# A change to a kernel

A Trainium2 kernel in raw Bass. Each change is traced through the code before it is run; then its result is given, and at the end why.

## The inputs

From the reference program:

~~~python
D_MODEL = 1024
BATCH = 1
SEQ = 1024
DEPTH = 1
CHUNK = 64
POOL_WIDTH = D_MODEL // 2
POOL_WINDOWS = (2, 4, 8, 16)
N_POOL_GROUPS = len(POOL_WINDOWS)
POOL_GROUP = POOL_WIDTH // N_POOL_GROUPS
ATTN_WIDTH = D_MODEL - POOL_WIDTH
HEAD_DIM = 64
N_HEADS = ATTN_WIDTH // HEAD_DIM
Q_BLOCK = 128
IN_WIDTH = POOL_WIDTH + 3 * ATTN_WIDTH + N_HEADS
N_EXPERTS = 32
TOP_K = 4
D_EXPERT = D_MODEL
SWIGLU_LIMIT = 7.0
SWIGLU_ALPHA = 1.702
EXPERT_BLOCK = 128
RMS_EPS = 1e-5
kernel_name = 'hybrid_pool_fox_moe_block'
_drawn_inputs = setup_inputs
def setup_inputs(seed: int = 0) -> dict:
    key = jax.random.key(seed)
    ks = jax.random.split(key, 16)
    f32 = jnp.float32
    L = DEPTH
    def nrm(k, shape, scale):
        return jax.random.normal(k, shape, f32) * scale
    return {
        'x': nrm(ks[0], (BATCH, SEQ, D_MODEL), 1.0),
        'g_mix': 1.0 + nrm(ks[1], (L, D_MODEL), 0.05),
        'w_in': nrm(ks[2], (L, D_MODEL, IN_WIDTH), D_MODEL ** -0.5),
        'b_forget': 2.0 + nrm(ks[3], (L, N_HEADS), 0.5),
        'w_pool': nrm(ks[4], (L, N_POOL_GROUPS, POOL_GROUP, POOL_GROUP), POOL_GROUP ** -0.5),
        'pool_scale': 1.0 + nrm(ks[5], (L, POOL_WIDTH), 0.1),
        'w_out': nrm(ks[6], (L, D_MODEL, D_MODEL), D_MODEL ** -0.5),
        'g_ffn': 1.0 + nrm(ks[7], (L, D_MODEL), 0.05),
        'w_router': nrm(ks[8], (L, D_MODEL, N_EXPERTS), D_MODEL ** -0.5),
        'b_router': nrm(ks[9], (L, N_EXPERTS), 0.01),
        'w_up': nrm(ks[10], (L, N_EXPERTS, D_MODEL, 2 * D_EXPERT), D_MODEL ** -0.5),
        'b_up': nrm(ks[11], (L, N_EXPERTS, 2 * D_EXPERT), 0.01),
        'w_down': nrm(ks[12], (L, N_EXPERTS, D_EXPERT, D_MODEL), D_EXPERT ** -0.5),
        'b_down': nrm(ks[13], (L, N_EXPERTS, D_MODEL), 0.01),
        'g_final': 1.0 + nrm(ks[14], (D_MODEL,), 0.05),
    }
def setup_inputs(seed=0):
    import zlib
    import numpy as np
    out = dict(_drawn_inputs(seed))
    spreads = {}
    factors = {'b_up': 8.0, 'b_down': 8.0}
    for name, (base, spread) in spreads.items():
        noise = np.random.default_rng([zlib.crc32(name.encode()), seed]).standard_normal(out[name].shape)
        drawn = base * np.exp(spread * noise) if base else spread * noise
        out[name] = __import__('jax').numpy.asarray(drawn.astype(out[name].dtype))
    for name, factor in factors.items():
        out[name] = (out[name] * factor).astype(out[name].dtype)
    return out
~~~

## The kernel

This version passes the check below. Parts that the changes do not touch are left out, as marked.

~~~python
from contextlib import ExitStack, nullcontext
import numpy as np
import concourse.bass as bass
from concourse import mybir
F32 = mybir.dt.float32
F32R = mybir.dt.float32r
BF16 = mybir.dt.bfloat16
I32 = mybir.dt.int32
U32 = mybir.dt.uint32
ALU = mybir.AluOpType
ACT = mybir.ActivationFunctionType
AX = mybir.AxisListType
P = 128
D = 1024
S = 1024
KT = D // P
# ... lines 17 to 29 left out
CW = 512
NCH = 6
# ... lines 32 to 34 left out
WIDTHS = (128, 136, 152, SLOTS)
NCLS = len(WIDTHS)
# ... lines 37 to 42 stand in the diff
    def take(self, name, shape, dt, at=None):
        size = 1
        for n in shape[1:]:
            size *= n
        size *= 2 if dt == BF16 else 4
        off = self.at if at is None else at
        if at is None:
            self.at += (size + 31) // 32 * 32
            assert self.at <= self.end, (name, self.at, self.end)
        return self.nc.alloc_sbuf_tensor_at(name, shape, dt, offset=off)
def build(nc, x, g_mix, w_in, b_forget, w_pool, pool_scale, w_out, g_ffn, w_router, b_router,
          w_up, b_up, w_down, b_down, g_final, ident_in, out):
    ctx = ExitStack()
    with ctx:
        def sem(name):
            return ctx.enter_context(nc.semaphore(name))
# ... lines 59 to 68 left out
        raw = [keep.take(f"weights{i}", [P, KT, CW], F32) for i in range(NCH)]
        raw_r = [keep.take(f"weights{i}_r", [P, KT, CW], F32R, at=raw_at + 4 * KT * CW * i) for i in range(NCH)]
# ... lines 71 to 82 left out
        psum = [ps[:, i * 512:(i + 1) * 512] for i in range(8)]
        psum2 = [ps[:, i * 1024:(i + 1) * 1024] for i in range(4)]
        s_raw = [sem(f"chunk_landed{i}") for i in range(NCH)]
        s_pd = sem("item_chunk_used")
# ... lines 87 to 90 left out
            return w[0, bass.ds(e, 1), :, c0:c0 + CW].rearrange("e (k p) n -> p (e k) n", p=P)
        def narrow_chunk(e, c):
# ... lines 93 to 98 stand in the diff
        w_out0 = w_out[0]
        pro_chunks = [cols(w_in0, PW + 2 * AW), cols(w_in0, 0), cols(w_in0, PW), cols(w_in0, PW + AW),
# ... lines 101 to 161 left out
        W_SLOT, HI_SLOT = (0, 2, 0, 2), (1, 3, 1, 3)
# ... lines 163 to 202 left out
        with nc.Block() as block:
            def w_round(act, c, q):
# ... lines 205 to 208 left out
                act.activation(quarter(raw_r[HI_SLOT[c]], q), quarter(raw[W_SLOT[c]], q), ACT.Copy).then_inc(s_va, 1)
            def w_rest(dve, c, q):
                dve.wait_ge(s_va, 4 * c + q + 1)
                dve.tensor_tensor(quarter(raw_r[W_SLOT[c]], q), quarter(raw[W_SLOT[c]], q),
                                  quarter(raw_r[HI_SLOT[c]], q).bitcast(F32), ALU.subtract).then_inc(s_vb, 1)
            def h_round(act, i):
                for b in range(2):
                    act.wait_ge(s_tr, 2 * i + b + 1)
                    act.activation(hT_r[:, 4 * b:4 * b + 4, i * P:(i + 1) * P],
                                   psum[4 + b][:].rearrange("p (k t) -> p k t", k=4), ACT.Copy).then_inc(s_hh, 1)
            def h_take_rest(dve, i):
                for b in range(2):
                    dve.wait_ge(s_hh, 2 * i + b + 1)
                    k, tok = slice(4 * b, 4 * b + 4), slice(i * P, (i + 1) * P)
                    dve.tensor_tensor(h_rest[:, k, tok], psum[4 + b][:].rearrange("p (k t) -> p k t", k=4),
                                      hT_r[:, k, tok].bitcast(F32), ALU.subtract).then_inc(s_hl, 1)
# ... lines 225 to 239 left out
            def _(sp):
# ... lines 241 to 244 left out
                for i in range(2, NT):
# ... lines 246 to 249 left out
                    if i == 3:
                        sp.dma_start(raw[W_SLOT[1]][:], pro_chunks[1]).then_inc(s_wi[1], 16)
# ... lines 252 to 259 left out
                sp.dma_start(raw[W_SLOT[2]][:], pro_chunks[2]).then_inc(s_wi[2], 16)
                sp.wait_ge(s_g, N_Q)
                sp.dma_start(raw[W_SLOT[3]][:], pro_chunks[3]).then_inc(s_wi[3], 16)
                for n in range(N_Q, GRP):
                    store(sp, n)
                    if n == N_Q + 12:
                        for slot in range(2):
                            sp.wait_ge(s_st[slot], stored_before(N_Q + slot + 4))
# ... lines 268 to 273 left out
            def _(pool):
# ... lines 275 to 293 left out
                for slot in range(4):
                    pool.wait_ge(s_st[slot], stored_before(8))
                for head in range(2):
                    load_v(pool, head, head)
            def evac(eng, n):
# ... lines 299 to 308 left out
                if n % 2 == 0:
                    eng.activation(dst, psum[n % 4][:], ACT.Copy).then_inc(s_ge[0], 1)
# ... lines 311 to 391 left out
            def _(dve):
# ... lines 393 to 440 left out
                for g in range(NG):
# ... lines 442 to 447 left out
                    src, w = u, 1
                    for lev in range(g + 1):
# ... lines 450 to 457 left out
                        src, w = dst, 2 * w
# ... lines 459 to 485 left out
            def _(pe):
# ... lines 487 to 513 left out
                def v_group(i):
# ... lines 515 to 517 left out
                    w, rest = raw_r[HI_SLOT[0]], raw_r[W_SLOT[0]]
# ... lines 519 to 565 left out
                for n in range(N_U, GRP):
# ... lines 567 to 570 left out
                    w, rest, f = raw_r[HI_SLOT[c]], raw_r[W_SLOT[c]], slice(t * P, (t + 1) * P)
# ... lines 572 to 627 left out
        def banks(n):
# ... lines 629 to 641 left out
        with nc.Block() as block:
# ... lines 643 to 660 left out
            def evac_pt(eng, j, n, parity):
                for tb, k0, blocks in banks(n):
# ... lines 663 to 667 left out
                    src = psum[5 + parity][:, 0:blocks * P].rearrange("p (k t) -> p k t", t=P)
# ... lines 669 to 673 left out
            def _(act):
# ... lines 675 to 689 left out
                with act.Fori(0, NH // 2) as j:
                    for n in range(QT):
# ... lines 692 to 698 left out
                        if n == 5:
                            act.wait_ge(s_mc, 32)
                            act.activation(yp_hi[:, bass.ds(j, 1), :], ypool[:, bass.ds(j, 1), :], ACT.Copy).then_inc(s_oh, 1)
                        if n in (9, 13):
# ... lines 703 to 705 left out
                            act.activation(raw_r[half][:, q, :], raw[4 + half][:, q, :], ACT.Copy).then_inc(s_oh, 1)
                round_y(NH // 2 - 1, INNER)
            @block.vector
            def _(dve):
                dve.sem_inc(s_E[1], 1)
                dve.sem_inc(s_yl[OUTER], 1)
                dve.sem_inc(s_yl[INNER], 1)
                dve.sem_inc(s_Oy, 1)
# ... lines 714 to 727 left out
                def rest_y(j, part):
                    dve.wait_ge(s_yh[part], j + 1)
                    dve.tensor_tensor(four_tiles(ya_lo, j, part), psum[5 + part][:].rearrange("p (a b t) -> p a b t", a=2, b=2),
                                      four_tiles(ya_hi, j, part).bitcast(F32), ALU.subtract).then_inc(s_yl[part], 1)
                for n in (0, 1, 2):
                    neg_max(0, n)
                with dve.Fori(0, NH // 2) as j:
                    for n in range(QT):
# ... lines 736 to 749 left out
                        if n == 7:
                            dve.wait_ge(s_oh, 3 * j + 1)
                            dve.tensor_tensor(yp_lo[:, bass.ds(j, 1), :], ypool[:, bass.ds(j, 1), :],
                                              yp_hi[:, bass.ds(j, 1), :].bitcast(F32), ALU.subtract).then_inc(s_ol, 1)
                        if n in (11, 15):
# ... lines 755 to 757 left out
                            dve.tensor_tensor(raw_r[4 + half][:, q, :], raw[4 + half][:, q, :],
                                              raw_r[half][:, q, :].bitcast(F32), ALU.subtract).then_inc(s_ol, 1)
# ... lines 760 to 763 left out
            def _(pe):
                pe.sem_inc(s_T, 6)
                pe.sem_inc(s_O, 4)
# ... lines 767 to 896 left out
        tb_r = m.take("bias_table", [P, 2 * D], F32R)
# ... lines 898 to 910 left out
        part = m.take("last_part", [NE, ITEMS], F32)
# ... lines 912 to 915 left out
        N_CLS, N_ROW = 6, 21
        m = phase()
# ... lines 918 to 926 stand in the diff
        sg_at = m.at
        sg = m.take("glu_sigmoid", [P, 4, SLOTS], F32)
# ... lines 929 to 932 left out
        sgr = m.take("sigmoid_rows", [P, 512], F32, at=sg_at)
# ... lines 934 to 939 left out
        wh = [m.take(f"w_rounded{i}", [P, 2 * D], F32R, at=whi_at + 8 * D * i if i < 4 else WH4_AT) for i in range(5)]
# ... lines 941 to 952 left out
        selu = m.take("expert_select_up", [P, P], F32R)
# ... lines 954 to 968 left out
        BLK = (P, SLOTS - P)
# ... lines 970 to 977 left out
        s_xe = [sem("xg_even_done"), sem("xg_odd_done")]
# ... lines 979 to 984 left out
        s_hf = sem("hidden_done")
        s_ua = sem("w_up_rounded")
# ... lines 987 to 993 stand in the diff
        s_uh = sem("hidden_r_done")
        s_ul = sem("hidden_rest_done")
# ... lines 996 to 998 left out
        s_bs = sem("expert_selects_done")
# ... lines 1000 to 1009 left out
        with nc.Block() as block:
# ... lines 1011 to 1025 left out
            def x_evac(eng, i, parity, blocks=2):
                for r in range(parity, 4, 2):
                    eng.wait_ge(s_xt, 4 * i + r + 1)
                    for b in range(blocks):
                        dst = xg[:, 2 * r:2 * r + 2, b * P:b * P + BLK[b]]
                        src = psum[4 + r][:, 2 * b * P:2 * (b + 1) * P].rearrange("p (k t) -> p k t", k=2)[:, :, 0:BLK[b]]
                        if parity == 0:
                            last = eng.activation(dst, src, ACT.Copy)
                        else:
                            last = eng.tensor_copy(dst, src)
                    last.then_inc(s_xe[parity], 1)
            @block.sync
            def _(sp):
# ... lines 1039 to 1052 left out
                for c in range(NCH):
# ... lines 1054 to 1056 left out
                    sp.dma_start(rows_of(raw[c], 2 if c < 4 else 4), narrow_chunk(e0, c)).then_inc(s_raw[c], 16)
                def next_chunks(i, narrow):
                    e = sp.value_load(tab[0:1, bass.ds(i + 1, 1)], min_val=0, max_val=NE - 1)
                    for c in range(NCH):
                        sp.wait_ge(s_pd, i * NCH + (c + 1))
                        if narrow:
                            sp.dma_start(rows_of(raw[c], 2 if c < 4 else 4), narrow_chunk(e, c)).then_inc(s_raw[c], 16)
                        else:
                            sp.dma_start(raw[c][:], item_chunk(e, c)).then_inc(s_raw[c], 16)
# ... lines 1066 to 1071 left out
                for i in range(NT):
                    if i % 4 == 0:
                        sp.wait_ge(s_pd, last * NCH + (1 + i // 4))
                    sp.dma_start(ac[i][:], acc_d[i * P:(i + 1) * P, :]).then_inc(s_fl[i // 4], 16)
                sp.wait_ge(s_pd, last * NCH + 3)
# ... lines 1077 to 1081 left out
            def _(pool):
# ... lines 1083 to 1130 left out
                pool.sem_inc(s_sd, 1)
# ... lines 1132 to 1139 left out
                with pool.Fori(0, n_items - 1) as i:
# ... lines 1141 to 1149 left out
                    pool.sem_inc(s_sd, 1)
                pool.wait_ge(s_cur, n_items + 1)
                pool.wait_ge(s_pd, last * NCH + 3)
# ... lines 1153 to 1165 left out
            def _(act):
                def root(i):
# ... lines 1168 to 1172 left out
                    act.activation(tiny[:, 4:5], tiny[:, 3:4], ACT.Sqrt, bias=epsb[:], scale=1.0 / D).then_inc(s_xs, 1)
                def h2_t(i, b):
# ... lines 1175 to 1177 left out
                    act.activation(h2t[i % 2][:, 4 * b:4 * b + 4, :], psum[4 + b][:].rearrange("p (k t) -> p k t", k=4),
                                   ACT.Copy).then_inc(s_te, 1)
                def h2_rows(i):
                    act.wait_ge(s_xi, i + 1)
                    act.activation(h2r[i % 4][:], h2r[i % 4][:], ACT.Copy, scale=rst2[:, i:i + 1]).then_inc(s_h2, 1)
# ... lines 1183 to 1199 left out
                for i in range(NT):
                    last = act.activation(gall[:, i, :], ex[:, i, :], ACT.Copy, scale=gsum[:, i, 1:2])
# ... lines 1202 to 1205 left out
                act.activation(tb_r[:, 0:D], bst[:, 0:D], ACT.Copy).then_inc(s_bh, 1)
                act.activation(tb_r[0:2 * NE, D:], bst[0:2 * NE, D:], ACT.Identity, bias=one[0:2 * NE, :]).then_inc(s_bh, 1)
                act.activation(tb_r[2 * NE:, D:], bst[2 * NE:, D:], ACT.Copy).then_inc(s_bh, 1)
                act.sem_inc(s_eva, 2)
                act.sem_inc(s_ye, 1)
# ... lines 1211 to 1213 left out
                def round_weights(i, c):
                    act.wait_ge(s_raw[c], 16 * i + 16)
                    for q in range(4):
                        act.activation(quarter(whi[c - 4], q), quarter(raw[c], q), ACT.Copy).then_inc(s_wa, 1)
                def round_hidden(i, part):
                    act.wait_ge(s_hf, 2 * i + part + 2)
                    act.activation(uh[:, 4 * part:4 * part + 4, :], hid[:, 4 * part:4 * part + 4, 0:P], ACT.Copy).then_inc(s_uh, 1)
# ... lines 1221 to 1226 left out
                def y_rest(item):
                    act.wait_ge(s_rd, 2 * item + 2)
                    for j in range(4):
                        q = slice(32 * j, 32 * j + 32)
                        last = act.activation(yr[1][0:32, 256 * j:256 * j + 256], psum[1][q, 0:256], ACT.Copy, scale=gc[q, 1:2])
                    return last
                def y_evac(i, w):
# ... lines 1234 to 1236 left out
                    for c in (4, 5):
                        act.wait_ge(s_pd, i * NCH + (c + 1))
                        for q in range(2):
                            last = act.activation(yr[0][:, (c - 4) * 512 + q * 256:(c - 4) * 512 + q * 256 + 256],
                                                  psum[2 * (c % 2)][:, q * 256:q * 256 + 256], ACT.Copy, scale=gc[:, 0:1])
                            if q == 0:
# ... lines 1243 to 1264 stand in the diff
                def select_down(i):
                    e = act.value_load(tab[0:1, bass.ds(i, 1)], min_val=0, max_val=NE - 1)
                    act.activation(selx[:], pme[:, bass.ds(e, 1)].to_broadcast([P, P]), ACT.Copy).then_inc(s_bs, 1)
                def sigmoid_rows(i, part):
                    if part == 0:
                        act.wait_ge(s_up, 5 * i + 2)
                    else:
                        act.wait_ge(s_pd, i * NCH + 4)
                    act.wait_ge(s_hf, 2 * i + part + 1)
                    act.activation(sgr[:], psum[part][:], ACT.Sigmoid, scale=ALPHA).then_inc(s_sg, 1)
                def hidden_round(i, part):
                    act.wait_ge(s_up, 5 * i + part + 4)
                    act.activation(uh[:, 4 * part:4 * part + 4, :], psum[6 + part][:].rearrange("p (k t) -> p k t", k=4),
                                   ACT.Copy).then_inc(s_uh, 1)
                def y_narrow(i):
                    act.wait_ge(s_sd, i + 1)
                    act.wait_ge(s_cur, i + 2)
                    for half in range(2):
                        act.wait_ge(s_rd, 2 * i + half + 1)
                        for q in range(2):
                            last = act.activation(yr[0][:, half * 512 + q * 256:half * 512 + q * 256 + 256],
                                                  psum[2 * half][:, q * 256:q * 256 + 256], ACT.Copy, scale=gc[:, 0:1])
                            if q == 0:
# ... lines 1288 to 1310 stand in the diff
                def item(i, w, blocks):
                    sigmoids(i, w)
# ... lines 1313 to 1315 left out
                def row_scale(source, j):
# ... lines 1317 to 1321 left out
                    act.activation(fs[:, NT + 2 + j:NT + 3 + j], fs[:, j:j + 1], ACT.Sqrt, bias=epsb[:],
                                   scale=1.0 / D).then_inc(s_fa2, 1)
                x_narrow(0)
# ... lines 1325 to 1332 stand in the diff
                    act.wait_ge(s_fl[i // 4], 64)
                    row_scale(ac[i][:], i)
# ... lines 1335 to 1342 left out
            def _(dve):
                step = [0]
                def done(ins):
                    step[0] += 1
                    ins.then_inc(s_dv, 1)
# ... lines 1348 to 1400 left out
                dve.tensor_tensor(ex[:], lg[:], top8[:, :, 0:1].to_broadcast([P, NT, NE]), ALU.subtract).then_inc(s_gl, 1)
                items = ioi[0:NE, :]
                count, over, rest = sm[:, 0:1], sm[:, 1:2], sm[:, 2:3]
# ... lines 1404 to 1427 left out
                done(dve.tensor_tensor(ina[:], ina[:], inb[:], ALU.subtract))
# ... lines 1429 to 1431 left out
                dve.scalar_tensor_tensor(out=row2[:, 1, :], in0=items, scalar=st[:, NCLS - 1:NCLS], in1=ina[:, NCLS - 1, :],
                                         op0=ALU.subtract, op1=ALU.mult)
                dve.tensor_scalar(row2[:, 0, :], tsum[:], ecol[:], None, ALU.mult)
                done(dve.tensor_tensor(part[:], tsum[:], ina[:, NCLS - 1, :], ALU.subtract))
# ... lines 1436 to 1438 left out
                done(dve.scalar_tensor_tensor(out=row2[:, 1, :], in0=row2[:, 1, :], scalar=float(SLOTS), in1=tsum[:],
                                              op0=ALU.mult, op1=ALU.subtract))
# ... lines 1441 to 1453 left out
                dve.sem_inc(s_tb, 1)
                def bias_tables():
# ... lines 1456 to 1461 left out
                    for r in (1, 3):
                        rest = slice(r * NE, (r + 1) * NE)
                        dve.tensor_tensor(tb_r[rest, 0:D], bst[rest, 0:D], tb_r[rest, 0:D].bitcast(F32), ALU.subtract)
                    rest = slice(NE, 2 * NE)
                    done(dve.scalar_tensor_tensor(out=tb_r[rest, D:], in0=bst[rest, D:], scalar=1.0,
                                                  in1=tb_r[rest, D:].bitcast(F32), op0=ALU.add, op1=ALU.subtract))
                    dve.sem_inc(s_bt, 1)
                dve.sem_inc(s_cur, 1)
                dve.sem_inc(s_hf, 1)
                dve.memset(gn[:], 0.0).then_inc(s_gn, 1)
                def position_col(i, blocks, steps=2):
                    slots = P if blocks == 1 else SLOTS
                    e = dve.value_load(tab[0:1, bass.ds(i, 1)], min_val=0, max_val=NE - 1)
                    dve.wait_ge(s_ip, i + 1)
                    dve.tensor_scalar(pcol[:].unsqueeze(2), posm[:, :, bass.ds(e, 1)], tbf[:, bass.ds(i, 1)], None,
                                      ALU.subtract).then_inc(s_pc, steps)
# ... lines 1478 to 1497 left out
                def weight_rest(i, c, quarters):
                    for q in quarters:
                        dve.wait_ge(s_wa, 8 * i + 4 * (c - 4) + q + 1)
                        dve.tensor_tensor(quarter(raw_r[c], q), quarter(raw[c], q), quarter(whi[c - 4], q).bitcast(F32),
                                          ALU.subtract).then_inc(s_wb, 1)
                def hidden_rest(i, part):
                    dve.wait_ge(s_uh, 2 * i + part + 1)
                    h = slice(4 * part, 4 * part + 4)
                    dve.tensor_tensor(ul[:, h, :], hid[:, h, 0:P], uh[:, h, :].bitcast(F32), ALU.subtract).then_inc(s_ul, 1)
                def evac(i, w, c, e):
                    dve.wait_ge(s_pd, i * NCH + (c + 1))
# ... lines 1509 to 1527 left out
                def gate_in(i):
                    e = dve.value_load(tab[0:1, bass.ds(i, 1)], min_val=0, max_val=NE - 1)
                    for b in range(2):
                        dve.wait_ge(s_rw[b], 16 * i + 16)
# ... lines 1532 to 1552 stand in the diff
                def lin_rows(i, part):
                    dve.wait_ge(s_up, 5 * i + 1 + 2 * part)
                    dve.tensor_scalar(lnr[:], psum[2 + part][:], LIMIT + 1.0, 1.0 - LIMIT, ALU.min, ALU.max).then_inc(s_evd, 2)
# ... lines 1556 to 1563 left out
                def hidden_t_rest(i, part):
                    dve.wait_ge(s_uh, 2 * i + part + 1)
                    h = slice(4 * part, 4 * part + 4)
                    dve.tensor_tensor(ul[:, h, :], psum[6 + part][:].rearrange("p (k t) -> p k t", k=4),
                                      uh[:, h, :].bitcast(F32), ALU.subtract).then_inc(s_ul, 1)
                def narrow(i, blocks):
                    position_col(i + 1, blocks, 1)
                    dve.wait_ge(s_ix, i + 1)
                    dve.tensor_copy(ixm[:], ixn[:]).then_inc(s_pc, 1)
# ... lines 1573 to 1580 stand in the diff
                    dve.wait_ge(s_gn, 2 * i + 2)
# ... lines 1582 to 1597 stand in the diff
                        piece_rest(i + 1, 0)
                        piece_rest(i + 1, 1)
# ... lines 1600 to 1611 left out
                x_rest(0)
                dve.wait_ge(s_rw[1], 16)
                dve.wait_ge(s_zy, 2)
                dve.wait_ge(s_bs, 1)
                piece_rest(0, 0)
                piece_rest(0, 1)
                def item(i, w, blocks):
# ... lines 1619 to 1622 left out
                    dve.tensor_copy(selx[:], pme[:, bass.ds(e, 1)].to_broadcast([P, P])).then_inc(s_bs, 2)
# ... lines 1624 to 1659 left out
                for half in range(2):
                    dve.wait_ge(s_pd, last * NCH + (half + 5))
# ... lines 1662 to 1667 left out
            def _(pe):
# ... lines 1669 to 1760 left out
                def group(i, w, c):
                    if c == 0:
                        pe.wait_ge(s_eva, 2 * i + 1)
                        pe.wait_ge(s_xe[0], 2 * i + 2)
                        pe.wait_ge(s_xe[1], 2 * i + 2)
# ... lines 1766 to 1769 left out
                    pe.wait_ge(s_raw[c], 16 * i + 16)
                    for t in range(4):
                        o = psum[2 * (c % 2) + t // 2][:, (t % 2) * w:(t % 2 + 1) * w]
                        for k in range(KT):
                            last = pe.matmul(o, raw[c][:, k, t * P:(t + 1) * P], xg[:, k, 0:w],
                                             start=(k == 0), stop=(k == KT - 1))
                    last.then_inc(s_pd, 1)
                def rest_product(i, part):
                    pe.wait_ge(s_hf, 2 * i + part + 2)
                    for k in range(4 * part, 4 * part + 4):
                        for j in range(4):
                            c, n = 4 + j // 2, 256 * (j % 2)
                            last = pe.matmul(psum[1][32 * j:32 * j + 32, 0:256], hid[:, k, P:], raw[c][:, k, n:n + 256],
                                             start=(k == 0), stop=False)
                    if part == 1:
                        for j in range(4):
                            last = pe.matmul(psum[1][32 * j:32 * j + 32, 0:256], selx[:, 0:32].bitcast(F32),
                                             tb_r[:, 256 * j:256 * j + 256].bitcast(F32), start=False, stop=True)
                    last.then_inc(s_rd, 1)
                def split_down(i, w, blocks, x_next):
                    for c in (4, 5):
                        pe.wait_ge(s_raw[c], 16 * i + 16)
                    pe.wait_ge(s_bs, 2 * i + 2)
                    for part in range(2):
# ... lines 1794 to 1797 left out
                        for c in (4, 5):
                            if part == 0:
                                pe.wait_ge(s_evd, 4 * i + c - 1)
                            for k in range(4 * part, 4 * part + 4):
                                if k % 2 == 0:
                                    pe.wait_ge(s_wa, 8 * i + 4 * (c - 4) + k // 2 + 1)
                                if part == 0 and x_next:
                                    x_transpose(k + 4 * (c - 4), blocks)
                                pe.matmul(psum[2 * (c % 2)][:], uh[:, k, :], whi[c - 4][:, k, :], start=(k == 0), stop=False)
                                pe.matmul(psum[2 * (c % 2)][:], ul[:, k, :], whi[c - 4][:, k, :], start=False, stop=False)
                    for c, part in ((4, 0), (5, 0), (4, 1), (5, 1)):
                        o = psum[2 * (c % 2)][:]
                        pe.wait_ge(s_wb, 8 * i + 4 * part + 2 * (c - 3))
                        for k in range(4 * part, 4 * part + 4):
                            pe.matmul(o, uh[:, k, :], raw_r[c][:, k, :], start=False, stop=False)
                        if part == 1:
                            pe.matmul(o, selx[:], tb_r[:, (c - 4) * CW:(c - 3) * CW], start=False, stop=True).then_inc(s_pd, 1)
                def x_narrow(i):
                    for k in range(KT):
                        last = pe.transpose(psum[4 + k // 4][:, k % 4 * P:(k % 4 + 1) * P], rows[0][:, k * P:(k + 1) * P], ident[:])
                        if k % 4 == 3:
                            last.then_inc(s_xt, 2)
# ... lines 1820 to 1889 stand in the diff
                                pe.wait_ge(ready, 2 * i + part + 1)
                            for k in (2 * pair, 2 * pair + 1):
                                for half in range(2):
                                    w = wh[slot][:, k % 2 * D + half * 512:k % 2 * D + half * 512 + 512]
                                    last = pe.matmul(psum[2 * half][:], u[:, k, :], w, start=(u is uh and k == 0), stop=False)
                        last.then_inc(s_fr, 1)
                    def down_rest(pair, half):
                        pe.wait_ge(s_wb, 8 * i + 2 * pair + 2)
                        rest = rows_of(raw_r[4 + pair // 2], 4)
                        for k in (2 * pair, 2 * pair + 1):
                            last = pe.matmul(psum[2 * half][:], uh[:, k, :], rest[:, k % 4, half * 512:half * 512 + 512],
                                             start=False, stop=False)
                        return last
# ... lines 1903 to 1908 left out
                    down_rest(1, 1).then_inc(s_pd, 1)
# ... lines 1910 to 1913 left out
                    pe.wait_ge(s_bs, 2 * i + 2)
                    for half in range(2):
                        last = down_rest(3, half)
                        if half == 1:
                            last.then_inc(s_pd, 1)
                        pe.matmul(psum[2 * half][:], selx[:], tb_r[:, half * 512:half * 512 + 512], start=False,
# ... lines 1920 to 1924 left out
                pe.sem_inc(s_ip, 1)
                pe.wait_ge(s_z, 3)
                index_product(0, 1)
                pe.wait_ge(s_tb, 1)
                ends = class_ends(pe)
# ... lines 1930 to 1936 stand in the diff
                    group(i, w, 0)
                    group(i, w, 1)
# ... lines 1939 to 1967 left out
~~~

## The check

Each version is built for the chip and then run in the instruction-level simulator with its race detector on. The run must end, and the outputs must be finite and agree with the reference within bounds. A version can fail by a data race, a semaphore race, a deadlock, NaN or inf, wrong values, a read of memory that it has not written, or a refusal by the build. The simulator fills memory that was never written with NaN and refuses most reads of bytes that still belong to an earlier tile. The race detector takes semaphore waits and drains, with what follows from them, as order. Queue order serves between TensorE's matmuls and transposes, except in the row-tile case below; on another engine it does not order a compute instruction's write after an earlier compute instruction's read, whatever the distance. It also counts as data races, when nothing orders them, two engines on one PSUM bank and 32-partition quadrant, reads included; two matmuls from different row tiles of one tiling mode into one bank and quadrant; and two Pool instructions in which different Q7 cores both read or both write the same 16 partitions, the cores being counted from each operand's start partition. A wait on an engine's compute instruction covers its earlier compute instructions. Most reads of SBUF or PSUM bytes last written under another tensor's name are refused, padding included.

## Change 1, to the kernel above

~~~diff
--- before.py
+++ after.py
@@ -37,6 +37,11 @@
 NFULL = 7
 NOBODY = 8192.0
 ROW = D + NE
+NATIVE = 1
+U_PIECES = KT - NATIVE
+AHEAD = 3
+PIECES = U_PIECES + 4
+SLOT = (0, 1, 2, 3, 0, 4, 1, 2, 0, 3, 4)
 class Map:
     def __init__(self, nc, at, end):
         self.nc, self.at, self.end = nc, at, end
@@ -93,6 +98,15 @@
             if c < 4:
                 return w_up[0, bass.ds(e, 1), 2 * P * c:2 * P * (c + 1), :].rearrange("e (k p) n -> p (e k) n", p=P)
             return w_down[0, bass.ds(e, 1), 4 * P * (c - 4):4 * P * (c - 3), :].rearrange("e (k p) n -> p (e k) n", p=P)
+        def piece_of(buffers, j):
+            if j < U_PIECES:
+                k = j + NATIVE
+                return k // 2, rows_of(buffers[k // 2], 2)[:, k % 2, :]
+            c = 4 + (j - U_PIECES) // 2
+            return c, rows_of(buffers[c], 2)[:, (j - U_PIECES) % 2, :]
+        def slot_free(i, j):
+            n = max(q for q in range(j - PIECES, j) if SLOT[q % PIECES] == SLOT[j])
+            return PIECES * i + n + 1 + PIECES
         def rows_of(buffer, k):
             return buffer[:].rearrange("p k n -> p (k n)").rearrange("p (k n) -> p k n", k=k)
         w_in0 = w_in[0]
@@ -918,9 +932,9 @@
         m.at, m.end = moe_at, late_at
         WH4_AT = yp_at + 4 * (4 * S + 3 * D)
         xs_at = m.at
-        xh = m.take("x_rounded", [P, KT - 2, P], F32R)
-        xl = m.take("x_rest", [P, KT - 2, P], F32R)
-        xw = m.take("x_whole", [P, 2, P], F32)
+        xh = m.take("x_rounded", [P, U_PIECES, P], F32R)
+        xl = m.take("x_rest", [P, U_PIECES, P], F32R)
+        xw = m.take("x_whole", [P, NATIVE, P], F32)
         xg = m.take("xg", [P, KT, SLOTS], F32, at=xs_at)
         gl_at = m.at
         gl = m.take("glu", [P, 4, SLOTS], F32)
@@ -987,7 +1001,6 @@
         s_ub = sem("w_up_rest_done")
         s_fr = sem("rounded_weights_used")
         s_up = sem("up_bank_done")
-        s_xh = sem("x_first_rounded")
         s_wa = sem("w_down_rounded")
         s_wb = sem("w_down_rest_done")
         s_rd = sem("rest_products")
@@ -1243,22 +1256,21 @@
                                 last.then_inc(s_ye, 2)
                         last.then_inc(s_eva, 1)
                 def round_piece(i, j):
-                    act.wait_ge(s_fr, 10 * i + j + 1)
-                    if j < 6:
-                        act.wait_ge(s_raw[1 + j // 2], 16 * i + 16)
-                        src = rows_of(raw[1 + j // 2], 2)[:, j % 2, :]
-                        act.activation(wh[j % 5][:], src, ACT.Copy).then_inc(s_ua, 1)
+                    c, src = piece_of(raw, j)
+                    act.wait_ge(s_fr, slot_free(i, j))
+                    act.wait_ge(s_raw[c], 16 * i + 16)
+                    ins = act.activation(wh[SLOT[j]][:], src, ACT.Copy)
+                    if j < U_PIECES:
+                        ins.then_inc(s_ua, 1)
                     else:
-                        d = 4 + (j - 6) // 2
-                        act.wait_ge(s_raw[d], 16 * i + 16)
-                        src = rows_of(raw[d], 2)[:, j % 2, :]
-                        act.activation(wh[j % 5][:], src, ACT.Copy).then_inc(s_wa, 2)
+                        ins.then_inc(s_wa, 2)
                 def x_narrow(i):
                     act.wait_ge(s_xt, 4 * i + 2)
-                    act.activation(xw[:], psum[4][:, 0:2 * P].rearrange("p (k t) -> p k t", k=2), ACT.Copy).then_inc(s_xe[0], 1)
-                    act.activation(xh[:, 0:2, :], psum[4][:, 2 * P:].rearrange("p (k t) -> p k t", k=2), ACT.Copy).then_inc(s_xh, 1)
+                    act.activation(xw[:], psum[4][:, 0:NATIVE * P].rearrange("p (k t) -> p k t", k=NATIVE), ACT.Copy)
+                    act.activation(xh[:, 0:4 - NATIVE, :], psum[4][:, NATIVE * P:].rearrange("p (k t) -> p k t", k=4 - NATIVE),
+                                   ACT.Copy).then_inc(s_xe[0], 1)
                     act.wait_ge(s_xt, 4 * i + 4)
-                    act.activation(xh[:, 2:, :], psum[5][:].rearrange("p (k t) -> p k t", k=4), ACT.Copy).then_inc(s_xe[0], 1)
+                    act.activation(xh[:, 4 - NATIVE:, :], psum[5][:].rearrange("p (k t) -> p k t", k=4), ACT.Copy).then_inc(s_xe[0], 1)
                 def select_up(i):
                     e = act.value_load(tab[0:1, bass.ds(i, 1)], min_val=0, max_val=NE - 1)
                     act.activation(selu[:], pmu[:, bass.ds(e, 1)].to_broadcast([P, P]), ACT.Copy).then_inc(s_bs, 1)
@@ -1288,23 +1300,23 @@
                                 last.then_inc(s_ye, 2)
                         last.then_inc(s_eva, 1)
                 def narrow(i, blocks):
-                    for j in range(2, 7):
+                    for j in range(AHEAD, U_PIECES + 1):
                         round_piece(i, j)
                     act.wait_ge(s_pd, i * NCH + 2)
                     select_down(i)
                     if blocks == 1:
                         select_up(i + 1)
+                    round_piece(i, U_PIECES + 1)
                     sigmoid_rows(i, 0)
+                    round_piece(i, U_PIECES + 2)
+                    sigmoid_rows(i, 1)
                     hidden_round(i, 0)
-                    sigmoid_rows(i, 1)
-                    round_piece(i, 7)
-                    round_piece(i, 8)
+                    round_piece(i, U_PIECES + 3)
                     hidden_round(i, 1)
-                    round_piece(i, 9)
                     if blocks == 1:
                         x_narrow(i + 1)
-                        round_piece(i + 1, 0)
-                        round_piece(i + 1, 1)
+                        for j in range(AHEAD):
+                            round_piece(i + 1, j)
                     y_narrow(i)
                     if blocks == 2:
                         x_evac(act, i + 1, 0, blocks)
@@ -1325,8 +1337,8 @@
                 act.wait_ge(s_bt, 1)
                 act.activation(s7[:], one[:], ACT.Sigmoid, scale=LIMIT * ALPHA)
                 select_up(0)
-                round_piece(0, 0)
-                round_piece(0, 1)
+                for j in range(AHEAD):
+                    round_piece(0, j)
                 act.wait_ge(s_zy, 2)
                 by_width(act, ends, narrow, item)
                 for i in range(NT):
@@ -1532,21 +1544,19 @@
                     dve.wait_ge(s_cur, i + 1)
                     dve.tensor_copy(gn[:, 0:1], rows[0][:, bass.ds(e + D, 1)]).then_inc(s_gn, 2)
                 def x_rest(i):
-                    dve.wait_ge(s_xh, i + 1)
-                    dve.tensor_tensor(xl[:, 0:2, :], psum[4][:, 2 * P:].rearrange("p (k t) -> p k t", k=2),
-                                      xh[:, 0:2, :].bitcast(F32), ALU.subtract).then_inc(s_xe[1], 1)
+                    dve.wait_ge(s_xe[0], 2 * i + 1)
+                    dve.tensor_tensor(xl[:, 0:4 - NATIVE, :], psum[4][:, NATIVE * P:].rearrange("p (k t) -> p k t", k=4 - NATIVE),
+                                      xh[:, 0:4 - NATIVE, :].bitcast(F32), ALU.subtract).then_inc(s_xe[1], 1)
                     dve.wait_ge(s_xe[0], 2 * i + 2)
-                    dve.tensor_tensor(xl[:, 2:, :], psum[5][:].rearrange("p (k t) -> p k t", k=4),
-                                      xh[:, 2:, :].bitcast(F32), ALU.subtract).then_inc(s_xe[1], 1)
+                    dve.tensor_tensor(xl[:, 4 - NATIVE:, :], psum[5][:].rearrange("p (k t) -> p k t", k=4),
+                                      xh[:, 4 - NATIVE:, :].bitcast(F32), ALU.subtract).then_inc(s_xe[1], 1)
                 def piece_rest(i, j):
-                    c = 1 + j // 2
-                    if j < 6:
-                        dve.wait_ge(s_ua, 6 * i + j + 1)
+                    if j < U_PIECES:
+                        dve.wait_ge(s_ua, U_PIECES * i + j + 1)
                     else:
-                        dve.wait_ge(s_wa, 8 * i + 2 * (j - 5))
-                    rest = rows_of(raw_r[c], 2)[:, j % 2, :]
-                    ins = dve.tensor_tensor(rest, rows_of(raw[c], 2)[:, j % 2, :], wh[j % 5][:].bitcast(F32), ALU.subtract)
-                    if j < 6:
+                        dve.wait_ge(s_wa, 8 * i + 2 * (j - U_PIECES + 1))
+                    ins = dve.tensor_tensor(piece_of(raw_r, j)[1], piece_of(raw, j)[1], wh[SLOT[j]][:].bitcast(F32), ALU.subtract)
+                    if j < U_PIECES:
                         ins.then_inc(s_ub, 1)
                     else:
                         ins.then_inc(s_wb, 2)
@@ -1573,8 +1583,8 @@
                     piece_rest(i, 2)
                     piece_rest(i, 3)
                     index(i + 1, blocks)
-                    piece_rest(i, 4)
-                    piece_rest(i, 5)
+                    for j in range(4, U_PIECES):
+                        piece_rest(i, j)
                     dve.wait_ge(s_sd, i + 1)
                     dve.wait_ge(s_ye, 4 * i + 1)
                     dve.wait_ge(s_eva, 2 * i + 2)
@@ -1582,16 +1592,16 @@
                     dve.wait_ge(s_pc, 3 * i + 5)
                     dve.tensor_copy(ixc[:], ixm[:])
                     dve.tensor_copy(gc[:], gn[:]).then_inc(s_cur, 1)
+                    piece_rest(i, U_PIECES)
                     lin_rows(i, 0)
-                    piece_rest(i, 6)
                     hidden_rows(i, 0)
+                    piece_rest(i, U_PIECES + 1)
                     hidden_t_rest(i, 0)
                     lin_rows(i, 1)
                     hidden_rows(i, 1)
-                    piece_rest(i, 7)
+                    piece_rest(i, U_PIECES + 2)
                     hidden_t_rest(i, 1)
-                    piece_rest(i, 8)
-                    piece_rest(i, 9)
+                    piece_rest(i, U_PIECES + 3)
                     if blocks == 1:
                         gate_in(i + 1)
                         x_rest(i + 1)
@@ -1820,70 +1830,69 @@
                 def narrow(i, blocks):
                     def n_of(bank):
                         return slice(bank * 512, bank * 512 + 512)
-                    def up(bank, x, w, stop=False):
-                        return pe.matmul(psum[bank][:], x, w, start=False, stop=stop)
+                    def up(bank, x, w, start=False, stop=False):
+                        return pe.matmul(psum[bank][:], x, w, start=start, stop=stop)
+                    def bias(bank):
+                        up(bank, selu[:], tb_r[:, n_of(bank)], start=True)
+                    def up_rounded(k, *banks):
+                        j = k - NATIVE
+                        pe.wait_ge(s_ua, U_PIECES * i + j + 1)
+                        for x in (xh, xl):
+                            for bank in banks:
+                                last = up(bank, x[:, j, :], wh[SLOT[j]][:, n_of(bank)])
+                        return last
+                    def up_rest(k, *banks):
+                        j = k - NATIVE
+                        pe.wait_ge(s_ub, U_PIECES * i + j + 1)
+                        for bank in banks:
+                            last = up(bank, xh[:, j, :], piece_of(raw_r, j)[1][:, n_of(bank)], stop=(k == KT - 1))
+                        return last
+                    pe.wait_ge(s_bs, 2 * i + 1)
+                    pe.wait_ge(s_xe[0], 2 * i + 1)
                     pe.wait_ge(s_raw[0], 16 * i + 16)
-                    pe.wait_ge(s_xe[0], 2 * i + 1)
                     for bank in (1, 3, 0, 2):
                         if bank % 2 == 0:
                             pe.wait_ge(s_eva, 2 * i + 1 + bank // 2)
-                        for k in range(2):
-                            last = pe.matmul(psum[bank][:], xw[:, k, :], rows_of(raw[0], 2)[:, k, n_of(bank)],
-                                             start=(k == 0), stop=False)
-                    last.then_inc(s_pd, 1)
-                    pe.wait_ge(s_bs, 2 * i + 1)
-                    for bank in range(4):
-                        up(bank, selu[:], tb_r[:, n_of(bank)])
-                    pe.wait_ge(s_xh, i + 1)
+                        bias(bank)
+                        up(bank, xw[:, 0, :], rows_of(raw[0], 2)[:, 0, n_of(bank)])
                     pe.wait_ge(s_xe[1], 2 * i + 1)
+                    up_rounded(1, 0, 1, 2, 3).then_inc(s_fr, 1)
+                    up_rest(1, 0, 1, 2, 3).then_inc(s_pd, 1)
                     index_product(i + 1, blocks)
-                    for k in (2, 3):
-                        pe.wait_ge(s_ua, 6 * i + k - 1)
-                        for x in (xh, xl):
-                            for bank in range(4):
-                                last = up(bank, x[:, k - 2, :], wh[k - 2][:, n_of(bank)])
-                        last.then_inc(s_fr, 1)
-                    for k in (2, 3):
-                        pe.wait_ge(s_ub, 6 * i + k - 1)
-                        for bank in range(4):
-                            last = up(bank, xh[:, k - 2, :], rows_of(raw_r[1], 2)[:, k - 2, n_of(bank)])
-                    last.then_inc(s_pd, 1)
+                    up_rounded(2, 0, 1, 2, 3).then_inc(s_fr, 1)
+                    up_rounded(3, 0, 1, 2, 3).then_inc(s_fr, 1)
+                    up_rest(2, 0, 1, 2, 3)
+                    up_rest(3, 0, 1, 2, 3).then_inc(s_pd, 1)
                     pe.wait_ge(s_xe[0], 2 * i + 2)
                     pe.wait_ge(s_xe[1], 2 * i + 2)
-                    def up_rounded(bank):
+                    up_rounded(4, 0, 1, 2, 3).then_inc(s_fr, 1)
+                    up_rounded(5, 0, 1, 2, 3).then_inc(s_fr, 1)
+                    up_rounded(6, 2, 0)
+                    up_rounded(7, 2, 0)
+                    for bank in (2, 0):
                         for k in range(4, KT):
-                            if bank == 2:
-                                pe.wait_ge(s_ua, 6 * i + k - 1)
-                            up(bank, xh[:, k - 2, :], wh[(k - 2) % 5][:, n_of(bank)])
-                            last = up(bank, xl[:, k - 2, :], wh[(k - 2) % 5][:, n_of(bank)])
-                        return last
-                    def up_rest(bank):
-                        for k in range(4, KT):
-                            if bank == 2:
-                                pe.wait_ge(s_ub, 6 * i + k - 1)
-                            last = up(bank, xh[:, k - 2, :], rows_of(raw_r[k // 2], 2)[:, k % 2, n_of(bank)], stop=(k == KT - 1))
-                            if bank == 1 and k % 2 == 1:
-                                last.then_inc(s_pd, 1)
-                        return last
+                            last = up_rest(k, bank)
+                        last.then_inc(s_up, 1)
+                    up_rounded(6, 3, 1).then_inc(s_fr, 1)
+                    up_rounded(7, 3, 1).then_inc(s_fr, 1)
+                    for k in range(4, KT):
+                        last = up_rest(k, 3)
+                    last.then_inc(s_up, 1)
+                    for k in range(4, KT):
+                        last = up_rest(k, 1)
+                        if k % 2 == 1:
+                            last.then_inc(s_pd, 1)
                     def hidden_transposes(part):
                         pe.wait_ge(s_hf, 2 * i + part + 2)
                         for t in range(4):
                             last = pe.transpose(psum[6 + part][:, t * P:(t + 1) * P], hdr[part][:, t * P:(t + 1) * P], ident[:])
                         last.then_inc(s_up, 1)
-                    up_rounded(2)
-                    up_rounded(0)
-                    up_rest(2).then_inc(s_up, 1)
-                    up_rest(0).then_inc(s_up, 1)
-                    up_rounded(3)
-                    up_rest(3).then_inc(s_up, 1)
-                    up_rounded(1).then_inc(s_fr, 4)
                     hidden_transposes(0)
-                    up_rest(1)
                     if blocks == 1:
                         x_rows_ready(i + 1)
                         x_narrow(i + 1)
                     def down_rounded(pair):
-                        slot, part = (6 + pair) % 5, pair // 2
+                        slot, part = SLOT[U_PIECES + pair], pair // 2
                         pe.wait_ge(s_wa, 8 * i + 2 * pair + 2)
                         for u, ready in ((uh, s_uh), (ul, s_ul)):
                             if pair % 2 == 0:
@@ -1930,7 +1939,7 @@
                 n_items = ends[-1]
                 pe.wait_ge(s_rw[0], 16)
                 pe.wait_ge(s_ix, 1)
-                pe.sem_inc(s_fr, 5)
+                pe.sem_inc(s_fr, PIECES)
                 x_narrow(0)
                 pe.wait_ge(s_bt, 1)
                 def item(i, w, blocks):
~~~

### Trace

1. Hunks in order.
- Constants: `NATIVE = 1`, `U_PIECES = 7`, `AHEAD = 3`, `PIECES = 11`, and `SLOT` over five `wh` buffers.
- Helpers: `piece_of` maps piece j to chunk and half; `slot_free` gives the `s_fr` value for reuse.
- SBUF: `xh`, `xl` become [P, 7, P] and `xw` [P, 1, P].
- Semaphore `s_xh` goes.
- ACT: `round_piece`, `x_narrow`, the order inside `narrow`, and the prologue with three pieces.
- DVE: `x_rest`, `piece_rest`, and the order in `narrow`.
- PE: bias first, `up_rounded(k, *banks)`, `up_rest(k, *banks)`, `down_rounded` slots, and initial `s_fr` of `PIECES`.

2. Space. Per partition the old three tiles took 3072 + 3072 + 1024 = 7168 bytes, and the new ones take 3584 + 3584 + 512 = 7680. `xg` starts at `xs_at` and covers 8·152·4 = 4864 bytes of the same area. Growth is 512 bytes; the total cannot be formed from the printed lines.

3. `slot_free` by hand, modulo the 11i term. For j=0, the last holder of slot 0 is q=-3, giving 9. Then j=1 gives 7, j=2 gives 8, j=3 gives 10, j=4 gives 12, j=5 gives 11, j=6 gives 13, j=7 gives 14, j=8 gives 16, j=9 gives 15 and j=10 gives 17. With `pe.sem_inc(s_fr, PIECES)`, the values for j=0 to 3 and j=5 are met at once in item 0.

4. PE increments of `s_fr` in item 0: `up_rounded(1..5)` give 12, 13, 14, 15, 16. The calls `up_rounded(6, 3, 1)` and `(7, 3, 1)` give 17 and 18, and four `down_rounded` give 22. That is 11 per item, in piece order. Pieces 5 and 6 are read for banks 2 and 0 first without an increment, and the increment follows the second pair of banks. PE's use of each slot is therefore protected.

5. Other counts. `s_ua` and `s_ub` get 7 per item, matching `U_PIECES * i + j + 1`. `s_wa` gets 4·2 = 8, and `piece_rest` waits 2(j-6), so 2, 4, 6, 8; PE waits 2·pair+2. `s_pd` rises after `up_rest(1)` to 1, after `up_rest(3)` to 2, after k=5 in bank 1 to 3, and after k=7 to 4. Chunk 0 holds k=0 and k=1, and both are consumed by `s_pd` 1. `s_up` gets banks 2, 0, 3 and then two transposes, five in all, as the waits want.

6. PSUM flags. `bias` is the first matmul in each bank with `start=True`, a 512-column write over all partitions. The later ones have `start=False`, and the last is `up_rest(7, ...)` with `stop`. Each bank is summed over k=0 once and over k=1..7 in three products. By the PSUM page the first matmul clears the bits of its bank, so the group is sound.

7. x transposes. ACT writes `xw[0]` and `xh[0:3]` from bank 4, then increments `s_xe[0]`. The `xw` write has no increment, but a wait on the second ACT instruction covers the earlier one. DVE reads bank 4 only after `s_xe[0]` 2i+1 and bank 5 after 2i+2. No two engines meet on those banks here.

8. Progress. ACT reaches `round_piece(0, 4)` and wants 12, which needs only `s_ua` 1, `s_xe` and the bias. Pieces 7 and 8 want 14 and 16, which PE reaches once ACT has rounded pieces 0 to 4. `sigmoid_rows(i, 1)` wants `s_pd` 4 and `s_hf` 2i+2; DVE gives the latter in `hidden_rows(i, 0)`, before `hidden_t_rest(i, 0)` waits for ACT's `hidden_round`. PE does not stop for hidden values before `s_pd` 4. No cycle appears. For the next item, `round_piece(i+1, 0)` wants piece 8's use, after both hidden rounds have been issued; that also moves.

9. A slot has a second reader. DVE's `piece_rest(i, j)` reads `wh[SLOT[j]]`, while `round_piece` waits only on PE's `s_fr` and the DMA's `s_raw`. Does each `s_fr` value imply that DVE's read of the old piece is finished? Take piece 4, which overwrites slot 0 with piece 0 in it. It waits for 11i+12, the increment on `up_rounded(1, 0, 1, 2, 3)`. Before that matmul PE has waited on `s_bs`, `s_xe[0]`, `s_raw[0]`, `s_eva`, `s_xe[1]` 2i+1 and `s_ua` 7i+1. The only one of these from DVE for this item is `s_xe[1]`, incremented in `x_rest(i)`. In DVE order `piece_rest(i, 0)` comes after `x_rest(i)`, both in the prologue and after `gate_in(i + 1)`. `up_rest(1)`, which waits on `s_ub` 7i+1, is issued after the `s_fr` increment.

10. Could ACT's own queue supply the order? Before `round_piece(i, 4)` come `round_piece(i, 3)`, with `s_fr` 11i+10 and `s_raw[2]`, and in the previous item `y_narrow(i-1)`, with `s_sd`, `s_cur` i+1 and `s_rd`. That `s_cur` is incremented before `lin_rows(i-1, 0)`, far ahead of `piece_rest(i, 0)`. `s_rd` follows products of item i-1. `s_raw[2]` follows `s_pd` of item i-1. In item 0 the waits `s_bt` and `s_zy` do not depend on `piece_rest(0, 0)`; DVE itself waits `s_zy` before that call. Nothing orders DVE's read of `wh[0]` before ACT's write of `wh[0]`.

11. The older code differed here: `index_product(i+1, blocks)` stood before the first `s_fr` increment, and DVE's `position_col(i + 1, blocks, 1)` follows `piece_rest(i, 1)`. The waits inside `index_product` are left out, but in the new order it stands after `up_rounded(1)`, so it cannot help piece 4 whatever it waits on.

12. Remaining reuses. Piece 6 over piece 1 waits for 13, after `up_rest(1)` and `index_product`; its closure depends on hidden waits. Piece 7 over piece 2 waits for 14, the increment of `up_rounded(3)`, ahead of `up_rest(2)` and its `s_ub` 7i+3; `piece_rest(i, 2)` is not covered by a printed wait. Piece 8 over piece 4 waits for 16 and `s_pd` 2, ahead of `up_rest(5)` and even `up_rest(4)`, so `piece_rest(i, 4)` is open too. Piece 9 comes after `sigmoid_rows(i, 0)`, whose `s_up` 5i+2 implies every `s_ub`, and is closed; piece 10 likewise. Pieces 0 to 2 of the next item follow `down_rounded` products gated by `s_ul`, after the DVE reads in question.

13. Weighing: values would probably come out right on a favourable timing, and counts and progress hold. The write of `wh[0]` by `round_piece(i, 4)` against the read in `piece_rest(i, 0)` has no semaphore path in the first narrow item already. The race detector goes by such paths, so the forecast is a data race on `w_rounded0`, with slots 2 and 0 again as later instances.

Verdict before the run: it fails with a data race (chance of passing: 6 in 100).

### Result

The version failed with a data race.

~~~text
RaceCondition: Single-core race (core 0)
WRITE(w_rounded0_3015) without proper synchronization with prior op READ(w_rounded0_3015) which is DVE instruction #509, but this WRITE is only synchronized with DVE instructions through #507.
Prior Instruction I-4653 : DVE TensorTensor wait:S[w_up_rounded]>=1 out=[dt.float32r@weights0_r_55_set+2048:[[4096, 128], [1, 2048]]] in=[dt.float32@weights0_49_set+2048:[[4096, 128], [1, 2048]], dt.float32@w_rounded0_3015_set:[[2048, 128], [1, 2048]]] op=AluOpType.subtract  update:S[w_up_rest_done]++1
Current Instruction I-3700 : ACT Activation wait:S[chunk_landed2]>=R[Activation_tmp_3692] out=[dt.float32r@w_rounded0_3015_set:[[2048, 128], [1, 2048]]] in=[dt.float32@weights2_51_set+2048:[[4096, 128], [1, 2048]], 0, 1, 0] func=ActivationFunctionType.Copy  update:S[w_up_rounded]++1
~~~

## Trying a fix

Step 9 found it: DVE's read I-4653 (#509) of `w_rounded0` is `piece_rest(0, 0)`, and ACT's write I-3700 is `round_piece(i, 4)`, synchronized with DVE only through #507. The repair makes reuse await `s_ub`; placing it in `round_piece` also mends pieces 6, 7 and 8.

~~~diff
--- before.py
+++ after.py
@@ -1259,4 +1259,7 @@
                     c, src = piece_of(raw, j)
                     act.wait_ge(s_fr, slot_free(i, j))
+                    old = max((q for q in range(j) if SLOT[q] == SLOT[j]), default=-1)
+                    if old >= 0:
+                        act.wait_ge(s_ub, U_PIECES * i + old + 1)
                     act.wait_ge(s_raw[c], 16 * i + 16)
                     ins = act.activation(wh[SLOT[j]][:], src, ACT.Copy)
~~~

Pieces 4, 6, 7, 8, 9 and 10 now await `s_ub` 7i+1, 2, 3, 5, 4 and 6, so DVE's reads precede each overwrite. Reuses across items follow `s_ul` or the `s_wb` wait before the next item's `s_fr`. Each awaited subtraction needs only pieces already rounded, so no cycle appears; `index(i + 1, blocks)` before `piece_rest(i, 4)` is partly unseen. A hidden second race remains a risk, but passing is more likely. Chance of passing: 77 in 100.

The patched version passed the check.

The run confirms the repair of the reported fault and that the added waits do not deadlock; the patched version was not run on a chip. It cures the fault, and ACT gives up overwriting a slot while DVE may still read it. Waits for pieces 9 and 10 repeat order that `s_up` supplied. "also mends pieces 6, 7 and 8" partly guesses at `index_product`'s left-out waits, and no run tested those pieces alone.

## Why change 1 failed

The Trainium skill's page "Trainium Architecture — The Big Picture" states the rule: engines run in parallel, and unsynchronized access to one memory is a real hazard. PE's release count speaks for PE's reads; it speaks for DVE's only where PE has waited for them before the increment, and before the increment to 11i+12 PE had not waited for `piece_rest(i, 0)`. Before the change `index_product(i + 1, blocks)` stood before the first `s_fr` increment; it likely carried DVE's order, but its waits are left out. A chip could subtract the wrong rounded piece (not run).

The trace in hindsight. The forecast was right. Step 9 decided it, and step 10 excluded an order through ACT's earlier waits. Step 2 takes 152 for `SLOTS` in the size of `xg`, but in `WIDTHS` 152 is the entry before `SLOTS`, whose value is left out, so the 4864 bytes are unsupported; the race does not turn on them. Step 12 has one false detail: "ahead of `up_rest(2)` and its `s_ub` 7i+3". `up_rest(2)` has j=1 and waits for 7i+2; 7i+3 belongs to `up_rest(3)`. Both follow the increment to 14, so the doubt about piece 7 stands. Steps 11 and 12 touch the left-out waits of `index_product`, and step 8 relies on `hidden_rows`, whose lines are left out. The failing run settles piece 4 over piece 0. The doubts about piece 7 over 2 and piece 8 over 4 were not reported; the patched version waits there for `s_ub` 7i+3 and 7i+5, so it has neither.

To carry over. When a change reorders the matmuls that release a rotating buffer, list every engine that reads the buffer and check that the writer's waits imply each read. Here the PE release count did not cover the Vector engine's subtraction from the same slot.
